# A change to a kernel

A Trainium2 kernel in Tile. Each change is traced through the code before it is run; then its result is given, and at the end why.

## The inputs

From the reference program:

~~~python
D_MODEL = 1024
BATCH = 1
SEQ = 1024
DEPTH = 1
SSM_WIDTH = D_MODEL // 4
SSM_GROUP = 16
SSM_GROUPS = SSM_WIDTH // SSM_GROUP
SSM_STATE = 64
RET_HEAD_DIM = 64
RET_WIDTH = D_MODEL // 4
RET_HEADS = RET_WIDTH // RET_HEAD_DIM
RET_CHUNK = 128
ATT_HEAD_DIM = 64
ATT_WIDTH = D_MODEL // 2
ATT_HEADS = ATT_WIDTH // ATT_HEAD_DIM
DILATED_BRANCHES = ((128, 1), (512, 4), (2048, 16))
ATT_BLOCK = 128
MIX_WIDTH = SSM_WIDTH + RET_WIDTH + ATT_WIDTH
IN_WIDTH = SSM_WIDTH + 4 * RET_WIDTH + 3 * ATT_WIDTH
D_FF = 4 * D_MODEL
DEEPNORM_ALPHA = (2 * DEPTH) ** 0.25
DEEPNORM_BETA = (8 * DEPTH) ** -0.25
LN_EPS = 1e-5
DT_MIN = 1e-3
DT_MAX = 1e-1
kernel_name = "hymba_s5_retnet_longnet_deepnorm"
_first_inputs = setup_inputs
_narrow_inputs = setup_inputs
~~~

The reference program's inputs, by name, type and shape:

~~~text
x: float32 [1, 1024, 1024]
w_in: float32 [1, 1024, 2816]
ssm_lambda_re: float32 [1, 16, 64]
ssm_lambda_im: float32 [1, 16, 64]
ssm_b_re: float32 [1, 16, 64, 16]
ssm_b_im: float32 [1, 16, 64, 16]
ssm_c_re: float32 [1, 16, 16, 64]
ssm_c_im: float32 [1, 16, 16, 64]
ssm_d: float32 [1, 256]
ssm_log_dt: float32 [1, 16]
ssm_w_glu: float32 [1, 256, 256]
ssm_b_glu: float32 [1, 256]
ssm_out_norm: float32 [1, 256]
ret_out_norm: float32 [1, 256]
attn_out_norm: float32 [1, 512]
w_out: float32 [1, 1024, 1024]
ln1_w: float32 [1, 1024]
ln1_b: float32 [1, 1024]
mlp_w1: float32 [1, 1024, 4096]
mlp_w2: float32 [1, 4096, 1024]
ln2_w: float32 [1, 1024]
ln2_b: float32 [1, 1024]
~~~

## The kernel

This version passes the check below. Parts that the changes do not touch are left out, as marked.

~~~python
import math
import types
from contextlib import ExitStack
import numpy as np
import concourse.bass as bass
import concourse.tile as tile
from concourse import mybir
from concourse._compat import with_exitstack
from concourse.masks import make_identity
F32 = mybir.dt.float32
F32R = mybir.dt.float32r
I32 = mybir.dt.int32
AF = mybir.ActivationFunctionType
ALU = mybir.AluOpType
PSUM = bass.MemoryType.PSUM
S = 1024
D = 1024
FF = 4096
NKT = D // 128
EPS = 1e-5
ALPHA = 2.0 ** 0.25
NH = 8
NU = 32
NQ = FF // 256
NF = 4
MORD = (0, 1, 2, 3)
SEQ = []
for _p in range(0, NH, 2):
    SEQ += [("far", _p, 0), ("far", _p + 1, 0), ("low", _p, 0), ("low", _p + 1, 0), ("low", _p, 1),
            ("low", _p + 1, 1), ("high", _p, 0), ("high", _p + 1, 0)]
XP = (4, 2, 1, 1, 1, 1, 1, 1)
LN1 = "DDDDAAAA"
LNF = "AAAADDD"
LNN = (1024,) * 5 + (512, 512)
LNW = (0,) * 6 + (512,)
LNB = (0,) * 7
TIE = 0.02
LAG = 2
DEPTH = 5
LOADW = 1
PICK = 2
NORMP = 0
ACTB = 0
JOBB = 15
VALA = 28
VALV = 4
WAG = "xb4.0"
JOBS = [("chunk", 768)] + [("tile", c + 128 * p) for p in range(2) for c in (512, 256)]
JOBS += [("chunk", 1024), ("tile", 0), ("tile", 128), ("chunk", 2304)]
JOBS += [("tile", c + 128 * p) for p in range(2) for c in (1280, 1792)] + [("chunk", 2560)]
JOBS += [("tile", c + 128 * p) for p in (2, 3) for c in (1280, 1792)]
# ... lines 52 to 54 left out
MAGIC = 12582912.0
NP = 532
TWO_PI = 2.0 * math.pi
PI_A = 6.28125
PI_B = float(np.float32(0.0019340515136718750))
PI_C = TWO_PI - PI_A - PI_B
GELU_C = math.sqrt(2.0 / math.pi)
RET_LG = [math.log(1.0 - 2.0 ** (-5.0 - h)) for h in range(4)]
# ... lines 63 to 69 left out
    for d, mult in ((384 + qi - x, lambda d: near(d) + far(d)), (128 + by_r - x[:, :256], near),
                    (4 * (128 + qi - x[:, :256]), far)):
# ... lines 72 to 85 left out
class Clock:
    LAT = {"pe": 0.2, "act": 0.14, "dve": 0.13, "pool": 0.1, "sp": 0.0}
    def __init__(self):
        self.t = {}
        self.writes = {}
        self.reads = {}
        self.avail = {}
        self.last = {}
        self.t["sp"] = 0.55
        self.queue, self.dma, self.lanes = 0.0, 0.0, [0.0] * 8
# ... lines 96 to 101 left out
        lo, p, n = ap.offset, 0, 1
# ... lines 103 to 111 left out
    def meet(a, b):
        if not (a[0] < b[1] and b[0] < a[1] and a[2] < b[3] and b[2] < a[3]):
            return False
        if a[4] == 0:
            a, b = b, a
        pitch, c0, c1 = a[4:]
        if pitch and b[4] == 0:
            b = b[:4] + (pitch, b[0] % pitch, b[0] % pitch + b[1] - b[0])
        return pitch == 0 or pitch != b[4] or b[6] > pitch or (c0 < b[6] and b[5] < c1)
    def ready(self, ins, outs=(), eng=None):
        r = 0.0
        for aps, books in ((ins, (self.writes,)), (outs, (self.writes, self.reads))):
            for ap in aps:
                name, s = self.span(ap)
                r = max(r, self.avail.get(name, 0.0))
                for book in books:
                    for d, t, e in book.get(name, ()):
                        if t > r and (aps is ins or e != eng) and self.meet(s, d):
                            r = t
        return r
    @staticmethod
    def shared(eng, ins, outs):
        if eng == "pool":
            return True
        big = [v for v in ins if int(np.prod(v.shape[1:])) > 2]
        wide = len(big) > 1 or (big and outs and int(np.prod(outs[0].shape[1:])) > 6)
        return eng == "dve" and bool(wide) and all(v.space != PSUM for v in ins + outs)
    def op(self, eng, cost, ins, outs):
        start = max(self.t.get(eng, 0.0), self.ready(ins, outs, eng))
        if self.shared(eng, ins, outs):
            start = max(start, self.t.get("port", 0.0))
            self.t["port"] = start + cost
        end = start + cost
        self.t[eng] = end
        self.note(ins, outs, end + self.LAT[eng], eng)
    def move(self, ins, outs, eng):
        if eng == "pool":
            self.op(eng, 1.0, ins, [])
            self.dma = max(self.dma, self.t[eng] + 0.65) + int(np.prod(outs[0].shape)) * 4 / 360e3
            return self.note(ins, outs, self.dma + 0.9, "dma")
        t = max(self.t["sp"], self.ready(ins, outs), self.lanes.pop(0))
        self.t["sp"] = t + 0.05
        dims = max(sum(k > 1 for _, k in v.ap) for v in ins + outs)
        self.queue = max(self.queue, t) + (0.475 if dims < 3 else 0.65)
        self.dma = max(self.dma, self.queue + 0.65) + int(np.prod(outs[0].shape)) * 4 / 360e3
        self.lanes.append(self.dma + 0.9)
        self.note(ins, outs, self.dma + 0.9, "dma")
    def note(self, ins, outs, end, eng):
        for aps, book in ((ins, self.reads), (outs, self.writes)):
            for ap in aps:
                name, s = self.span(ap)
                keep = [d for d in book.get(name, ()) if not (
                    s[0] <= d[0][0] and d[0][1] <= s[1] and s[2] <= d[0][2] and d[0][3] <= s[3]
                    and (s[4] == 0 or s[4:] == d[0][4:]) and (book is self.writes or d[2] == eng))]
                book[name] = keep + [(s, end, eng)]
                self.last[name] = max(self.last.get(name, 0.0), end)
@types.coroutine
def ask(what):
    yield what
class Engine:
    def __init__(self, eng, name, clock):
        self.eng, self.name, self.clock = eng, name, clock
# ... lines 174 to 205 left out
class Stream:
    def __init__(self, clock):
        self.clock = clock
        self.flags = set()
        self.parts = []
        self.room = {}
        self.hold = 0
    def add(self, rank, coro):
        part = [rank, coro, None]
        self.parts.append(part)
        self.step(part)
    def step(self, part):
        try:
            part[2] = part[1].send(None)
        except StopIteration:
            self.parts.remove(part)
    def start(self, part, blocked):
        kind, *w = part[2]
        c = self.clock
# ... lines 225 to 239 left out
    def run(self):
        while self.parts:
            self.parts.sort(key=lambda p: p[0])
            best, blocked = None, {}
            for part in self.parts:
                r = self.start(part, blocked)
                if r is not None and (best is None or r < best[0] - TIE):
                    best = (r, part)
            if best is None:
                raise RuntimeError("waiting for %s" % [(q[0], q[1].__qualname__, q[2][:2]) for q in self.parts])
            self.step(best[1])
async def when(w, early=0.0):
# ... lines 252 to 256 left out
def trunk_kernel(ctx: ExitStack, tc: tile.TileContext, t_in, out):
# ... lines 258 to 261 left out
    G = lambda n: t_in[n]
# ... lines 263 to 270 left out
    cst = ctx.enter_context(tc.tile_pool(name="cst", bufs=1))
    bigp = ctx.enter_context(tc.tile_pool(name="bigp", bufs=1))
    up = ctx.enter_context(tc.tile_pool(name="up", bufs=NU))
    hp = ctx.enter_context(tc.tile_pool(name="hp", bufs=4))
    sm = ctx.enter_context(tc.tile_pool(name="sm", bufs=2))
    pp = ctx.enter_context(tc.tile_pool(name="pp", bufs=8, space=PSUM))
    dram = ctx.enter_context(tc.tile_pool(name="dram", bufs=1, space=bass.MemoryType.DRAM))
    mix_d = dram.tile([8, 128, S], F32, name="mix_d")
    v_d = [dram.tile([S, 256], F32, name=f"v_d{p}") for p in range(4)]
    u_d = [dram.tile([128, 1024], F32, name=f"u_d{a}") for a in range(2)]
    ker_d = dram.tile([2, 16, 15, 128], F32, name="ker_d")
    x1_d = [dram.tile([128, D], F32, name=f"x1_d{t}") for t in range(8)]
    r_d = [[dram.tile([128, n, 2, 512], F32, name=f"r_d{i}_{j}") for i, n in enumerate((2, 1, 2, 2))]
           for j in range(NQ // 2)]
    st_ = Stream(clock)
    flag = st_.flags.add
    tags = {}
    async def take(pool_, shape, dt, tag, bufs, name, spare):
# ... lines 289 to 291 left out
        t = pool_.tile(list(shape), dt, tag=tag, bufs=bufs, name=name)
# ... lines 293 to 295 left out
    def free(*tiles):
        for t in tiles:
            if isinstance(t, (list, tuple)):
                free(*t)
            else:
                room = st_.room[tags.pop(t.tensor.name)]
                room[0] += 1
                room[1].append(clock.last[t.tensor.name])
    def U(shape, dt=F32, name="u", spare=2):
        return take(up, shape, dt, "u", NU, name, spare)
    async def Us(n, shape, dt=F32, name="u", spare=2):
        return [await U(shape, dt, name, spare) for _ in range(n)]
    def H(shape, dt=F32, name="h"):
        return take(hp, shape, dt, "h", 4, name, 0)
    def PM(shape=(128, 512), name="pm"):
        return take(pp, shape, F32, "main", 3, name, 0)
    def PS(shape=(128, 512), name="ps"):
        return take(pp, shape, F32, "side", 5, name, 0)
    def SM(shape, name, bufs=2):
        return take(sm, shape, F32, name, bufs, name, 0)
    def f(ap):
        return ap.bitcast(F32)
    async def tt(eng, o, a, b, op):
        await eng.tensor_tensor(out=o, in0=a, in1=b, op=op)
    async def stt(o, a, s, b, op0, op1):
        await dve.scalar_tensor_tensor(out=o, in0=a, scalar=s, in1=b, op0=op0, op1=op1)
    async def tsc(o, a, s1, s2, op0, op1):
        await dve.tensor_scalar(out=o, in0=a, scalar1=s1, scalar2=s2, op0=op0, op1=op1)
    M, A_, SUB = ALU.mult, ALU.add, ALU.subtract
    async def mm(ps, a, b, start, stop, open_=False):
        await ask(("op", "pe", [a, b], [ps]))
        nc.tensor.matmul(ps, a, b, start=start, stop=stop, skip_group_check=open_)
# ... lines 328 to 332 left out
        clock.op("pe", 0.107, [a, idn], [ps])
    async def mm3(ps, ah, al, bh, bl, first, last, open_=False):
        await mm(ps, ah, bh, first, open_, open_)
        await mm(ps, ah, bl, False, open_, open_)
        await mm(ps, al, bh, False, open_ or last, open_)
    ident = cst.tile([128, 128], F32, name="ident")
    make_identity(nc, ident)
    ones = cst.tile([128, 128], F32, name="ones")
    nc.gpsimd.memset(ones, 1.0)
    nhalf = cst.tile([128, 1], F32, name="nhalf")
    nc.gpsimd.memset(nhalf, -0.5)
    cols = cst.tile([128, 24], F32, name="cols")
    rss = cols[:, 0:8]
    retw, ssmw, bglu, attw = cols[:, 8:10], cols[:, 10:12], cols[:, 12:14], cols[:, 16:20]
    SQ = cst.tile([128, S], F32, name="SQ")
    async def w_dma(src, shape, spare=2):
        raw = await U(shape, name="wraw", spare=spare)
        await sp.dma_start(out=raw, in_=src)
        return raw
    async def sub_lo(lo, raw, hi, pick=PICK):
        await when([hi, raw])
        n = int(np.prod(lo.shape[1:]))
        t, r = clock.t, clock.ready([hi, raw], [lo])
        r = max(r, t.get("port", 0.0))
        late = max(t.get("dve", 0.0), r) + pick + 0.00104 * n > max(t.get("pool", 0.0), r) + 0.0021 * n
        await tt(pool if late else dve, lo, raw, f(hi), SUB)
    async def w_split(raw, shape, hi=None, lo=None):
        hi = await U(shape, F32R, "whi") if hi is None else hi
        await act.copy(hi, raw)
        lo = await U(shape, F32R, "wlo") if lo is None else lo
        await sub_lo(lo, raw, hi)
        free(raw)
        return hi, lo
    def kp_view(src):
        return src.rearrange("(k p) c -> p k c", p=128)
    XA = bigp.tile([128, NKT, S], F32R, tag="A", name="XA")
    XB = bigp.tile([128, NKT, S], F32R, tag="B", name="XB")
    async def split_half(src, a, hi, lo):
        ps = await PS((128, 4, 128), "ps_x")
        for i in range(4):
            k = 4 * a + i
            await tr(ps[:, i], src[:, k * 128:(k + 1) * 128], ident)
        await act.copy(hi, ps)
        await tt(dve, lo, ps, f(hi), SUB)
        free(ps)
    xts = {}
    async def load_x():
        for t in range(8):
            xts[t] = await U([128, NKT, 128], name="xt")
            for a in range(XP[t]):
                n = NKT // XP[t]
                k = slice(n * a, n * a + n)
                await sp.dma_start(out=xts[t][:, k], in_=x_t[t][:, k])
                flag(f"xload{t}.{a}")
                if t == 0:
                    await when(f"wload0.{a}")
            flag(f"xload{t}")
    async def split_x():
        for t in range(8):
            tok = slice(t * 128, (t + 1) * 128)
            for a in range(XP[t]):
                n = NKT // XP[t]
                k = slice(n * a, n * a + n)
                await when(f"xload{t}.{a}")
                await act.copy(XA[:, k, tok], xts[t][:, k])
                await sub_lo(XB[:, k, tok], xts[t][:, k], XA[:, k, tok], 0.0)
                flag(f"x{t}.{n * a}")
# ... lines 400 to 446 left out
    async def split_w():
        for j, (kind, _) in enumerate(JOBS):
            if j == 0:
# ... lines 450 to 452 left out
                for i in range(2):
                    await when(f"wload0.{2 * i}")
                    raw, (hi, lo) = wraw[0][i], whl[2 * i:2 * i + 2]
                    for k in range(0, 4, 2):
                        await when(f"wload0.{2 * i + k // 2}")
                        await act.copy(hi[:, k:k + 2], raw[:, k:k + 2])
                        await sub_lo(lo[:, k:k + 2], raw[:, k:k + 2], hi[:, k:k + 2], 0.0)
                        flag(f"w0.{4 * i + k}")
# ... lines 461 to 463 left out
            await when(f"job{j - 1}")
            wsplit[j] = [await w_split(w, w_shape[kind]) for w in wraw.pop(j)]
            flag(f"wsplit{j}")
    async def evacuate(j, groups, evac, name, queue):
# ... lines 468 to 478 left out
            def done(i, ps):
                sums.append(ps)
                flag(f"sum{j}.{i}")
# ... lines 482 to 485 left out
    T = {}
    async def ev_rv(tp, ps):
        if tp == 0:
            T["rv"] = await Us(2, [128, 4, 256], name="rv", spare=0)
        await act.copy(T["rv"][tp // 2][:, 2 * (tp % 2):2 * (tp % 2) + 2], ps)
        free(ps)
    async def ev_rg(tp, ps):
# ... lines 493 to 495 left out
        await act.activation(th, ps, AF.Tanh, scale=0.5)
        await stt(T["sg"][tp // 2][:, 2 * (tp % 2):2 * (tp % 2) + 2], th, 1.0, ps, A_, M)
        free(th, ps)
    def ev_rq(p):
        async def g(th, ps):
            if th == 0:
                T["rq", p], T["rqx", p] = await Us(2, [128, S], name="rq", spare=0)
            await act.copy(T["rq", p][:, th * 512:(th + 1) * 512], ps)
            await tt(dve, T["rqx", p][:, th * 512:(th + 1) * 512].rearrange("p (n q) -> p n q", q=128),
                     ps.rearrange("p (n q) -> p n q", q=128),
                     xiT[:, p:p + 1, :].to_broadcast([128, 4, 128]), M)
            free(ps)
        return g
    def ev_rk(p):
        async def g(th, ps):
            if th == 0:
                T["rk", p] = await U([128, S], name="rk", spare=0)
            await act.mul(T["rk", p][:, th * 512:(th + 1) * 512], ps, 0.125)
            free(ps)
        return g
# ... lines 516 to 531 left out
    def ev_av(c):
        async def g(tp, ps):
            if tp == 0:
                T["av", c] = await Us(2, [128, 4, 256], name="av", spare=0)
            await act.copy(T["av", c][tp // 2][:, 2 * (tp % 2):2 * (tp % 2) + 2], ps)
            free(ps)
        return g
    def ev_qk(p, kind, scale):
        async def g(th, ps):
            if th == 0:
                T[kind, p] = await U([128, S], name=kind, spare=0)
            await act.mul(T[kind, p][:, th * 512:(th + 1) * 512], ps, scale)
            free(ps)
        return g
# ... lines 546 to 549 left out
    def qk_jobs(p):
        return [(fm_groups, ev_qk(p, "aq", -0.125), None), (fm_groups, ev_qk(p, "ak", 1.0), f"qk{p}")]
    jobs += qk_jobs(0) + qk_jobs(1) + [(tm_groups, ev_av(1), "av1")] + qk_jobs(2) + qk_jobs(3)
    tabs = up.tile([128, 1024], F32, tag="u", bufs=NU, name="tabs")
# ... lines 554 to 560 left out
        await sp.dma_start(out=tabs, in_=G("c_tabs"))
    cuts = {}
    def carve(*shape, rows=128, keep=False):
        n = int(np.prod(shape))
        cut = cuts["k" if keep else "p"]
        if cut[1] % S + n > S:
            cut[1] += S - cut[1] % S
        v = cut[0][cut[1] // S][:rows, cut[1] % S:cut[1] % S + n]
        cut[1] += n
        names = "abcd"[:len(shape)]
        if len(shape) > 1:
            v = v.rearrange(f"p ({' '.join(names)}) -> p {' '.join(names)}", **dict(zip(names, shape)))
        return v
# ... lines 574 to 580 left out
    async def ssm_params():
        await when("xload7")
        small = await U([128, S], name="small")
        await sp.dma_start(out=small[:, 0:NP], in_=G("params"))
        await sp.dma_start(out=small[0:8, NP:NP + 258], in_=G("rates"))
# ... lines 586 to 606 left out
        ps = await PS((128, 3, 8), "ps_prm")
# ... lines 608 to 659 left out
        PR, PI = carve(9, 8), carve(9, 8)
# ... lines 661 to 703 left out
        QR, QI = carve(12, 8, keep=True), carve(12, 8, keep=True)
# ... lines 705 to 715 left out
        V = await Us(2, [128, 8, 8, 16], name="V", spare=0)
# ... lines 717 to 725 left out
        def pw(k):
            return (v[:, k].unsqueeze(2).to_broadcast([128, 8, 16]) for v in (PR, PI))
# ... lines 728 to 740 left out
        C = carve(2, 8, 16)
        ps = await PS((128, 2, 128), "ps_c")
# ... lines 743 to 756 left out
        for ri, src in enumerate((bbr, bbi)):
# ... lines 758 to 791 left out
    async def ssm():
        await when("prm")
        st_.hold = 3
        await when("u")
        VT, CA, Tz = T.pop("VT"), T.pop("CA"), T.pop("Tz")
        QR, QI = T.pop("Q")
        UT = [T.pop(("UT", a)) for a in range(2)]
        X = await Us(2, [128, 8, 16, 8], name="X", spare=0)
# ... lines 800 to 828 left out
        CR = [carve(8, 16, keep=True) for ri in range(2)]
# ... lines 830 to 852 left out
        st_.hold = 0
# ... lines 854 to 885 left out
        await sp.dma_start(out=wg, in_=kp_view(G("ssm_w_glu")[0]))
# ... lines 887 to 925 left out
        ps = await PS((128, 8, 64), "ps_rs")
# ... lines 927 to 933 left out
    async def retention():
# ... lines 935 to 938 left out
        R = await Us(2, [128, 4, 2, 128], name="R")
        for a in range(2):
            await pool.memset(R[a], 0.0)
        for np_ in range(4):
# ... lines 943 to 1007 left out
            await dve.tensor_scalar_add(rst, mv[:, :, :, 1], EPS)
            await tt(pool, rst, rst, nhalf.unsqueeze(2).to_broadcast([128, 2, 4]), ALU.pow)
            await when([rst])
            on = await H([128, 2, 256], name="on")
# ... lines 1012 to 1016 left out
            if sg is None:
                await when("rg")
                sg = T["sg"]
            await tt(pool, on, on, sg[np_ // 2][:, 2 * (np_ % 2):2 * (np_ % 2) + 2], M)
            await when([on])
            ps = await PS((128, 2, 256), "ps_rT")
            for k in range(2):
                for i in range(2):
                    await tr(ps[:, k, i * 128:(i + 1) * 128], on[:, i, k * 128:(k + 1) * 128], ident)
            free(on)
            yo = await H([128, 2, 256], name="yo")
# ... lines 1028 to 1037 left out
    def counted(key, n):
        count[key] = count.get(key, 0) + 1
        return count[key] == n
    async def stacks():
        for h in range(NH):
# ... lines 1043 to 1051 left out
            Qs = await U([128, S], F32R, "Qs")
            await act.copy(Qs[b], aq[b])
            KH = await U([128, S], F32R, "KH")
            await act.copy(KH[b], ak[b])
            await sub_lo(Qs[ob], aq[b], Qs[b])
            await dve.tensor_copy(KH[ob], f(KH[b]))
            KL = await U([128, S], F32R, "KL")
            await sub_lo(KL[b], ak[b], KH[b])
            await when([KL[b]])
            await act.copy(KL[ob], f(KL[b]))
            if e == 1:
                free(aq, ak)
            stk[h] = (Qs, KH, KL, bias)
            flag(f"stk{h}")
    async def values(p):
# ... lines 1067 to 1071 left out
        for a in range(2):
            V = await U([128, 4, 2, 2, 64], F32R, "v")
            hi, lo = (V[:, :, :, s_] for s_ in range(2))
            src = raw[a].rearrange("p t (h d) -> p t h d", h=4)[:, :, 2 * (p % 2):2 * (p % 2) + 2]
            await act.copy(hi, src)
            await sub_lo(lo, src, hi)
            if p % 2:
# ... lines 1079 to 1084 left out
        for a in range(2):
            W = await U([128, 4, 2, 2, 64], F32R, "w")
# ... lines 1087 to 1090 left out
    def scored(h):
        if counted(("sc", h), 3):
            Qs, KH, KL, bias = stk[h]
            free(Qs, KH, KL, bias)
            flag(f"sc{h}")
    async def far(i_, h):
        Qs, KH, KL, bias = stk[h]
        p, e = h // 2, h % 2
        if e == 0:
            T["stat", p] = None
            T["stat", p] = await SM([128, 4, 4, 2, 2], "stat")
            flag(f"stat{p}")
        await when(f"stat{p}")
        stat = T["stat", p]
        by_r = await U([128, 4, 4, 32], F32R, "by_r")
        await act.copy(by_r, Qs[:, 512:].rearrange("p (s a r) -> p s r a", s=4, r=4))
        P = await Us(2, [128, 4, 256], name="far")
        for y in (1, 0):
            s = P[y]
            for j in range(0, 4, 2):
# ... lines 1111 to 1116 left out
                for i, (q, k) in enumerate(qk):
                    await mm(ps[:, i], q, KH[:, k], i == 0, False)
                for i, (q, k) in enumerate(qk):
                    await mm(ps[:, i], q, KL[:, k], False, i == 1)
                for i in range(2):
                    await dve.tensor_tensor_reduce(
# ... lines 1123 to 1125 left out
        scored(h)
        free(by_r)
        for y in (1, 0):
            for j in range(4):
                await act.activation(P[y][:, j], P[y][:, j], AF.Exp, scale=-1.0, bias=stat[:, y, j, e, 0:1],
                                     accum_out=stat[:, y, j, e, 1:2])
        T["far", h] = P
        flag(f"val{i_}")
        if counted(("far", p), 2):
            st_.add(1.7, join(p))
    async def join(p):
        stat = T["stat", p]
        for i in range(4):
            for j in range(4):
                a, b = slice(32 * i, 32 * i + 32), slice(32 * j, 32 * j + 32)
                await act.copy(stat[b, 2, i], stat[a, 1, j])
                await dve.tensor_copy(stat[b, 3, i], stat[a, 0, j])
        await when([stat])
        both = stat.rearrange("p (o y) j e k -> p o (y j e) k", o=2)
        wk = await SM([128, 3, 16], "wk")
        tmp = await SM([128, 2, 16], "wk2")
        await tt(dve, wk[:, 0], both[:, 0, :, 0], both[:, 1, :, 0], ALU.min)
        await tt(dve, tmp, wk[:, 0:1].to_broadcast([128, 2, 16]), both[:, :, :, 0], SUB)
        await act.activation(tmp, tmp, AF.Exp)
        await tt(dve, wk[:, 1:3], tmp, both[:, :, :, 1], M)
        await tt(dve, wk[:, 1], wk[:, 1], wk[:, 2], A_)
        await dve.reciprocal(wk[:, 2], wk[:, 1])
        fac = await SM([128, 2, 4, 2], "fac")
        await tt(dve, fac.rearrange("p y j e -> p (y j e)"), tmp[:, 0], wk[:, 2], M)
        free(wk, tmp, stat)
        T["fac", p] = fac
        flag(f"fac{p}")
    async def high(i_, h):
        await when(f"fac{h // 2}")
        fac = T["fac", h // 2]
        P = T.pop(("far", h))
        await when(f"W{h // 2}")
        for y in range(2):
            for j in range(4):
                await dve.tensor_scalar_mul(P[y][:, j], P[y][:, j], fac[:, y, j, h % 2:h % 2 + 1])
        if counted(("fac", h // 2), 2):
            free(fac)
        pts = []
        st_.add(1.99 + 0.01 * i_, high_values(i_, h, pts))
        for g, tiles in enumerate((((0, 1), (1, 0), (2, 1), (3, 0)), ((1, 1), (2, 0), (3, 1), (0, 0)),
# ... lines 1171 to 1176 left out
            for i, (j, a) in enumerate(tiles):
                await tr(ps[:, i], src[:, j, 128 * a:128 * a + 128], ident)
            pt = await U([128, 2, 512], F32R, "pt", spare=0)
            psf = ps.rearrange("p a b -> p (a b)")
            await act.copy(pt[:, 0], psf)
            await tt(dve, pt[:, 1], psf, f(pt[:, 0]), SUB)
            free(ps)
# ... lines 1184 to 1188 left out
    async def high_values(i_, h, pts):
        p = h // 2
        V, W = T["V", p], T["W", p]
        po = None
        for g in range(4):
# ... lines 1194 to 1207 left out
            for n, (v, o, k) in enumerate(terms):
                v = v[:, h % 2].rearrange("p s d -> p (s d)")
                for s_ in range(2):
                    await mm(o, v, pt[:, s_, k], g == n == s_ == 0, g == 3 and n == 3 and s_ == 1)
            free(pt)
            flag(f"pv{i_}.{g}")
# ... lines 1214 to 1218 left out
    async def block(i_, h, m):
        Qs, KH, KL, bias = stk[h]
        Pn, hold = [], []
        for i in range(2):
# ... lines 1223 to 1232 left out
            ps = await PS(name="ps_s")
            await mm(ps[:, :n], Qs[:, q], KH[:, :n], True, False)
            await mm(ps[:, :n], Qs[:, q], KL[:, :n], False, True)
            off = (3 - qb) * 128
            await dve.tensor_tensor_reduce(out=s[:, :n], in0=ps[:, :n], in1=bias[:, off:off + n], scale=1.0,
# ... lines 1238 to 1241 left out
        for s, mn, n in Pn:
# ... lines 1243 to 1246 left out
            if NORMP and n % 256:
                await tt(pool, s[:, :n], s[:, :n], l[:, 1:2].to_broadcast([128, n]), M)
            else:
                await dve.tensor_scalar_mul(s[:, :n], s[:, :n], l[:, 1:2])
# ... lines 1251 to 1255 left out
        for kp in range(m + 1):
# ... lines 1257 to 1260 left out
            for i in range(2):
                for kb in range(2):
                    if kp == m and kb > i:
                        continue
                    c0 = 256 * kb + (0 if kp == m and kb else 128 * i)
                    await tr(ps[:, c0:c0 + 128], Pn[i][:, (2 * kp + kb) * 128:(2 * kp + kb + 1) * 128], ident)
            pt = await U([128, 2, 512], F32R, "pt", spare=0)
            w = 384 if kp == m else 512
            await act.copy(pt[:, 0, :w], ps[:, :w])
            await tt(dve, pt[:, 1, :w], ps[:, :w], f(pt[:, 0, :w]), SUB)
            free(ps)
# ... lines 1272 to 1275 left out
    async def block_values(i_, h, m, pts):
        p, e = h // 2, h % 2
        V = T["V", p]
# ... lines 1279 to 1296 left out
    async def mixed(h, po, c0, n, ms, classes=1):
# ... lines 1298 to 1334 left out
        await sp.dma_start(out=t, in_=G(name)[0:1].to_broadcast([128, D]))
        return t
    lnw, sts, stats = {}, {}, {}
    async def layer_norm(t, w, b_, last=None):
# ... lines 1339 to 1381 left out
    def big(tag, shape, name, dt=F32R):
        t = bigp.tile(shape, dt, tag=tag, name=name)
        clock.avail[t.tensor.name] = clock.last[bigs[tag].tensor.name]
        bigs[tag] = t
        return t
    x1 = []
    raws, hls, hs = {}, {}, {}
# ... lines 1389 to 1402 left out
    async def out_b_split(g):
        await when(f"mbl{2 - 2 * g}.0")
        B = big("B", [128, 8, D], "MB") if g else None
# ... lines 1406 to 1437 left out
    async def add_b(t, dh, g, ps, v):
# ... lines 1439 to 1442 left out
        else:
            await when(f"xb{t}.{dh}")
            if ACTB:
                sc = await H([128, 512], name="ossm")
                await act.activation(sc, ps, AF.Copy, scale=rss[:, t:t + 1])
                await tt(pool, v[:, c], v[:, c], sc, A_)
                free(sc)
            else:
# ... lines 1451 to 1453 left out
    WA = []
    async def out_a_load():
        await when(WAG)
        await when(f"val{VALA}")
        for k in range(4):
            if k >= 2:
                await when(f"wa{k - 2}")
            raws["wa", k] = await w_dma(w_out[(4 + k) * 128:(5 + k) * 128, :], [128, D], 4)
            flag(f"wal{k}")
    async def out_a_weights():
# ... lines 1464 to 1473 left out
    async def out_a_mix():
# ... lines 1475 to 1477 left out
        for j, m in enumerate(MORD):
# ... lines 1479 to 1483 left out
            hi, lo = await U([128, 4, 256], F32R, "mah"), await U([128, 4, 256], F32R, "mal")
            await act.copy(hi[:, 0:3], raw)
            await sub_lo(lo[:, 0:3], raw, hi[:, 0:3])
            free(raw)
            await when(f"sq3.{m}")
            mix = T["mix", 3]
            await act.copy(hi[:, 3], mix[:, q])
            await sub_lo(lo[:, 3], mix[:, q], hi[:, 3])
            if j == 3:
# ... lines 1493 to 1495 left out
            for i in range(2):
                await mm(psr[:, i, 0:2], SQ[:, (2 * m + i) * 128:(2 * m + i + 1) * 128], ones[:, 0:2], True, True)
            rt = await SM([128, 2], "rt", 4)
            await tsc(rt, psr[:, :, 0], 1.0 / 512, EPS, M, A_)
            free(psr)
            await tt(pool, rt, rt, nhalf.to_broadcast([128, 2]), ALU.pow)
            T["ma", m] = (hi, lo, rt)
            flag(f"ma{m}")
    XO = {}
    async def x_operands(t):
        tk = slice((t % 4) * 128, (t % 4 + 1) * 128)
        d0, d1 = slice(0, 512), slice(512, 1024)
        if t < 4:
# ... lines 1509 to 1512 left out
            for a, n in enumerate((1, 2)):
                await split_half(x1[t], a, XO["B"][:, a, 0, :, tk], XO["B"][:, a, 1, :, tk])
            flag(f"xop{t}")
            if counted("xo0", 4):
# ... lines 1517 to 1523 left out
        u, v = x1[t - 4], x1[t]
        t12 = await U([128, D], name="t12", spare=0)
        t34 = await U([128, D], name="t34", spare=0)
        await tt(dve, t12[:, d0], v[:, d0], u[:, d0], SUB)
        await tt(pool, t34[:, d0], v[:, d1], v[:, d0], SUB)
        await tt(dve, t12[:, d1], v[:, d1], t12[:, d0], SUB)
        await tt(pool, t34[:, d1], u[:, d1], t12[:, d1], SUB)
        free(u)
        if counted(("xv", t), 2):
            free(v)
        st_.add(-0.5 + 0.01 * t, x_sums(t, t12))
        for a, n in enumerate((7, 4)):
            await split_u(n, t34, a, tk)
        free(t34)
        xo_done(7, 4)
    def xo_done(*ns):
        for n in ns:
            if counted(("xo", n), 4):
                if n in (5, 6):
                    XO[n] = [(XO["A"][:, n - 5, 0, k], XO["A"][:, n - 5, 1, k]) for k in range(4)]
                else:
                    XO[n] = [(XO["u", n][k // 2][0][:, k % 2], XO["u", n][k // 2][1][:, k % 2]) for k in range(4)]
                flag(f"xo{n}")
    async def split_u(n, src, a, tk):
        if ("u", n) not in XO:
            XO["u", n] = []
            XO["u", n] = [(await U([128, 2, 512], F32R, "xoh", spare=0), await U([128, 2, 512], F32R, "xol", spare=0))
                          for _ in range(2)]
            flag(f"xou{n}")
        await when(f"xou{n}")
        await when([src])
        ps = await PS((128, 4, 128), "ps_x")
        for i in range(4):
            await tr(ps[:, i], src[:, (4 * a + i) * 128:(4 * a + i + 1) * 128], ident)
        for k2, (hi, _) in enumerate(XO["u", n]):
            await act.copy(hi[:, :, tk], ps[:, 2 * k2:2 * k2 + 2])
        await when([hi[:, :, tk]])
        for k2, (hi, lo) in enumerate(XO["u", n]):
            await tt(dve, lo[:, :, tk], ps[:, 2 * k2:2 * k2 + 2], f(hi[:, :, tk]), SUB)
        free(ps)
    async def x_last(t):
        await split_u(3, x1[t], 1, slice((t % 4) * 128, (t % 4 + 1) * 128))
        if counted(("xv", t), 2):
            free(x1[t])
        xo_done(3)
    async def x_sums(t, t12):
        tk = slice((t % 4) * 128, (t % 4 + 1) * 128)
        await when("normed")
        if "A" not in XO:
            XO["A"] = big("A", [128, 2, 2, 4, 512], "XOA")
        for a in (1, 0):
            await when([t12])
            await split_half(t12, a, XO["A"][:, a, 0, :, tk], XO["A"][:, a, 1, :, tk])
        free(t12)
        xo_done(5, 6)
    async def norm1(t):
        await layer_norm(t, lnw["ln1_w"], lnw["ln1_b"])
        await when([x1[t]])
        await sp.dma_start(out=x1_d[t], in_=x1[t])
        if counted("ln1", 8):
            free(lnw["ln1_w"], lnw["ln1_b"])
        st_.add(-0.5 + 0.01 * t, x_operands(t))
    async def out_a():
        for j, m in enumerate(MORD):
            await when(f"ma{m}")
            hi, lo, rt = T.pop(("ma", m))
            for i in range(2):
                t = 2 * m + i
# ... lines 1592 to 1612 left out
    UORD = (1, 6, 5, 7, 2, 4, 3)
    wop, su = {}, {}
    async def up_load():
        for q in range(NF):
            if q < 2:
                await when(f"ma{MORD[2 + q]}")
            else:
                await when(f"ue{q - 2}.1")
            raws["f", q] = await w_dma(w1_d[2 * q].rearrange("p (k c) -> p k c", k=2), [128, 2, 512], spare=4)
            flag(f"ulf{q}")
        for q in range(NQ):
# ... lines 1624 to 1627 left out
            else:
                await when(f"uq{q - 2}")
            raws["u", q] = [await w_dma(w1_d[2 * q + i].rearrange("p (k c) -> p k c", k=2), [128, 2, 512], spare=4)
                            for i in range(2)]
            flag(f"ul{q}")
    async def up_sums():
        for q in range(NQ):
            await when(f"ul{q}")
            wa, wb = raws["u", q]
            s1 = await U([128, 2, 512], name="ws", spare=3)
            s3 = await U([128, 2, 512], name="ws", spare=3)
            raws["us", q] = s1, s3
            await tt(dve, s1[:, 0], wb[:, 0], wb[:, 1], A_)
            await tt(dve, s1[:, 1], s1[:, 0], wa[:, 0], SUB)
            await tt(dve, s3[:, 0], wa[:, 0], wb[:, 0], SUB)
            await tt(dve, s3[:, 1], wa[:, 1], s1[:, 1], SUB)
            flag(f"us{q}")
    async def up_cast():
        for q in range(NF):
            await when(f"ulf{q}")
            for n in (1, 2):
                op = await U([128, 2, 512], F32R, "wop", spare=3)
                await act.copy(op[:, 0], raws["f", q][:, n - 1])
                st_.add(6.2, up_lo(q, n, op, raws["f", q][:, n - 1], ("uf", q), 2, lambda q=q: free(raws.pop(("f", q)))))
        for q in range(NQ):
            for n in UORD if q >= NF else [n for n in UORD if n not in (1, 2)]:
                await when(f"ul{q}" if n in (1, 2, 4) else f"us{q}")
                wa, wb = raws["u", q]
                s1, s3 = raws.get(("us", q), (None, None))
                src = {1: lambda: wa[:, 0], 2: lambda: wa[:, 1], 4: lambda: wb[:, 1], 5: lambda: s1[:, 0],
                       6: lambda: s1[:, 1], 7: lambda: s3[:, 0], 3: lambda: s3[:, 1]}[n]()
                op = await U([128, 2, 512], F32R, "wop", spare=3)
                await act.copy(op[:, 0], src)
                st_.add(6.2, up_lo(q, n, op, src, ("uw", q), 7 if q >= NF else 5,
                                   lambda q=q: free(raws.pop(("u", q)), raws.pop(("us", q)))))
    async def up_lo(q, n, op, src, key, total, last):
        await when([op[:, 0]])
        await tt(dve, op[:, 1], src, f(op[:, 0]), SUB)
        wop[q, n] = op
# ... lines 1667 to 1669 left out
    async def product(q, n, ps, first):
# ... lines 1671 to 1673 left out
        for k in range(4):
            w = slice(k * 128, (k + 1) * 128)
            await mm3(ps, op[:, 0, w], op[:, 1, w], *XO[n][k], first and k == 0, k == 3, True)
        free(op)
        st_.add(1, up_evac(q, n))
    async def up_mm(q, part):
        for n in part:
            if n in (1, 6, 5):
                su[q, "ps", n] = await (PM() if n == 1 else PS())
                await product(q, n, su[q, "ps", n], True)
            else:
                await when(f"ue{q}.{ {7: 6, 2: 1, 4: 7, 3: 7}[n] }")
                await product(q, n, su[q, "ps", {7: 6, 2: 1, 4: 6, 3: 5}[n]], False)
    async def up_evac(q, n):
        a, b, c = (su.get((q, "ps", i)) for i in (1, 6, 5))
        if n == 1:
            su[q, "a"] = await U([128, 2, 512], name="sa", spare=0)
            await act.copy(su[q, "a"][:, 0], a)
            flag(f"ue{q}.1")
            return
# ... lines 1694 to 1732 left out
        await sp.dma_start(out=d[0][:, 0], in_=sa[:, 1])
        await sp.dma_start(out=d[0][:, 1], in_=sb[:, 1])
        await sp.dma_start(out=d[1], in_=rb[:, 1:2])
# ... lines 1736 to 1743 left out
        await sp.dma_start(out=d[2], in_=s1)
        await sp.dma_start(out=d[3], in_=s3)
        free(s1, s3)
        flag(f"rd{q}")
    DORD = (1, 5, 6, 3, 2, 7, 4)
    ROP = {1: (0, 0), 2: (0, 1), 4: (1, 0), 5: (2, 0), 6: (2, 1), 7: (3, 0), 3: (3, 1)}
    NJ = NQ // 2
    NL = 4
    K = {}
    dop = {}
    async def down_load():
        K["t"] = None
        for i, n in enumerate(DORD):
            for j in range(NJ):
                if i == 0:
                    await when(f"uq{NQ - 1}" if j > 0 else f"uq{NQ - 2}")
                    await when(f"rd{2 * j + 1}")
                ahead = i * NJ + j - (2 if i < 5 else NL)
                if ahead >= 0:
                    await when(f"dn{ahead // NJ}.{ahead % NJ}")
                if i == 0 and j == 0:
                    await when("bfree")
                    K["t"] = big("B", [128, NJ, 2, 512], "K", F32)
                ri, rk = ROP[n]
                r = await U([128, 2, 512], name="rraw", spare=4)
                await sp.dma_start(out=r, in_=r_d[j][ri][:, rk])
                blk = {1: (0,), 5: (1,), 6: (3,), 3: (3,), 7: (3, 1), 2: (2,), 4: (2,)}[n]
                ws = []
                for b_ in blk:
                    w = K["t"][:, j] if n == 1 else await U([128, 2, 512], name="wraw", spare=4)
                    await sp.dma_start(out=w, in_=w2_d[b_, j].rearrange("p (a c) -> p a c", a=2))
                    ws.append(w)
                raws["d", n, j] = r, ws
                flag(f"dl{n}.{j}")
    async def down_split():
        for n in DORD:
            for j in range(NJ):
                await when(f"dl{n}.{j}")
                r, ws = raws.pop(("d", n, j))
                k = K["t"][:, j]
                src = ws[0]
                if n in (5, 6, 4):
                    await tt(dve, k, ws[0], k, SUB)
                    free(ws)
                    src, ws = k, []
                elif n == 7:
                    await tt(dve, ws[0], ws[0], ws[1], SUB)
                    free(ws.pop())
                if n == 1:
                    ws = []
                out = []
                for v in (r, src):
                    hi = await U([128, 2, 512], F32R, "doh", spare=2)
                    await act.copy(hi, v)
                    lo = await U([128, 2, 512], F32R, "dol", spare=2)
                    await when([hi])
                    await tt(dve, lo, v, f(hi), SUB)
# ... lines 1801 to 1815 left out
        def put(c):
            return sp.dma_start(out=out_d[t * 128:(t + 1) * 128, c], in_=x1[t][:, c])
# ... lines 1818 to 1837 left out
    async def down():
        a = [await (PM() if s_ < 3 else PS(name="pm")) for s_ in range(4)]
        b = [await PS() for s_ in range(4)]
        before = {6: 1, 3: 5, 2: 3, 7: 6, 4: 7}
        for n in DORD:
            ps = a if n in (1, 6, 7, 4) else b
            late = NJ - NL if n == DORD[-1] else NJ
            for j in range(late):
# ... lines 1846 to 1848 left out
                for s_ in range(4):
# ... lines 1850 to 1852 left out
                    for e in range(2):
                        await mm3(ps[s_], rh[:, e, tk], rl[:, e, tk], wh[:, e], wl[:, e],
                                  n in (1, 5, 2) and j == 0 and e == 0, j == NJ - 1 and e == 1, True)
                    if j == NJ - 1:
                        st_.add(0, down_evac(n, s_, ps[s_]))
                free(dop.pop((n, j)))
            for s_ in range(4 if late < NJ else 0):
                tk = slice(s_ * 128, (s_ + 1) * 128)
                for j in range(late, NJ):
                    await when(f"ds{n}.{j}")
                    rh, rl, wh, wl = dop[n, j]
                    for e in range(2):
                        await mm3(ps[s_], rh[:, e, tk], rl[:, e, tk], wh[:, e], wl[:, e], False, j == NJ - 1 and e == 1, True)
                st_.add(0, down_evac(n, s_, ps[s_]))
    async def mlp():
# ... lines 1868 to 1881 left out
    for rank, part in ((-2, load_x()), (-1.9, load_w()), (-1.5, split_x()), (-1.8, load_tabs()),
                       (0, retention()), (1, ssm()), (1.5, stacks()), *((1.6 + 0.01 * p, values(p)) for p in range(4)), (1.7, attention()),
                       (1.2, ssm_params()), (1.55, split_w()), (10, dense(jobs)),
                       (2.9, load_x1()), (3, out_b_load(1)), (1.56, out_b_split(1)), (3.05, out_b_load(0)), (1.57, out_b_split(0)), (3.2, out_a_load()), (3.3, out_a_weights()),
                       (3.4, out_a_mix()), (11, out_b(0)), (10.5, out_b(1)), (9, out_a()), (6.1, up_load()), (6.15, up_sums()), (6.2, up_cast()), (6.1, down_load()), (6.2, down_split()), (6.05, load_x2()), (12, mlp())):
        st_.add(rank, part)
    st_.run()
_INS = ["x", "ssm_w_glu", "w_out", "ln1_w", "ln1_b", "ln2_w", "ln2_b"]
def host_arrays(inputs):
    src = {n: np.ascontiguousarray(inputs[n]) for n in _INS}
# ... lines 1892 to 1917 left out
def kernel(**inputs):
# ... lines 1919 to 1922 left out
    for n, a in host_arrays({n: np.asarray(a) for n, a in inputs.items()}).items():
        arrays["in_" + n] = a
        t_in[n] = nc.dram_tensor("in_" + n, a.shape, mybir.dt.from_np(a.dtype), kind="ExternalInput").ap()
    out = nc.dram_tensor("out_0", (1, S, D), F32, kind="ExternalOutput").ap()
# ... lines 1927 to 1931 left out
~~~

## The check

Each version is built for the chip and then run in the instruction-level simulator with its race detector on. The run must end, and the outputs must be finite and agree with the reference within bounds. A version can fail by a data race, a semaphore race, a deadlock, NaN or inf, wrong values, a read of memory that it has not written, or a refusal by the build. The simulator fills memory that was never written with NaN and refuses most reads of bytes that still belong to an earlier tile. Tile gives a tile its slot at its first write; tiles of one tag take their slots in the order in which the code first writes them, while other ready work may be reordered; a deadlock over slots is found when the kernel is built.

## Change 1, to the kernel above

~~~diff
--- before.py
+++ after.py
@@ -33,7 +33,7 @@
 LNF = "AAAADDD"
 LNN = (1024,) * 5 + (512, 512)
 LNW = (0,) * 6 + (512,)
-LNB = (0,) * 7
+LNB = (1024,) * 4 + (0,) * 3
 TIE = 0.02
 LAG = 2
 DEPTH = 5
@@ -345,6 +345,8 @@
     rss = cols[:, 0:8]
     retw, ssmw, bglu, attw = cols[:, 8:10], cols[:, 10:12], cols[:, 12:14], cols[:, 16:20]
     SQ = cst.tile([128, S], F32, name="SQ")
+    negid = cst.tile([128, 128], F32R, name="negid")
+    nc.vector.tensor_scalar_mul(negid, ident, -1.0)
     async def w_dma(src, shape, spare=2):
         raw = await U(shape, name="wraw", spare=spare)
         await sp.dma_start(out=raw, in_=src)
@@ -367,13 +369,17 @@
         return src.rearrange("(k p) c -> p k c", p=128)
     XA = bigp.tile([128, NKT, S], F32R, tag="A", name="XA")
     XB = bigp.tile([128, NKT, S], F32R, tag="B", name="XB")
-    async def split_half(src, a, hi, lo):
+    async def split_half(src, a, hi, lo, by_pe=False):
         ps = await PS((128, 4, 128), "ps_x")
         for i in range(4):
             k = 4 * a + i
             await tr(ps[:, i], src[:, k * 128:(k + 1) * 128], ident)
         await act.copy(hi, ps)
-        await tt(dve, lo, ps, f(hi), SUB)
+        if by_pe:
+            await mm(ps, negid, hi, False, True, True)
+            await act.copy(lo, ps)
+        else:
+            await tt(dve, lo, ps, f(hi), SUB)
         free(ps)
     xts = {}
     async def load_x():
@@ -1138,20 +1144,26 @@
         for i in range(4):
             for j in range(4):
                 a, b = slice(32 * i, 32 * i + 32), slice(32 * j, 32 * j + 32)
-                await act.copy(stat[b, 2, i], stat[a, 1, j])
-                await dve.tensor_copy(stat[b, 3, i], stat[a, 0, j])
+                await act.copy(stat[b, 2:4, i], stat[a, 0:2, j])
         await when([stat])
-        both = stat.rearrange("p (o y) j e k -> p o (y j e) k", o=2)
         wk = await SM([128, 3, 16], "wk")
         tmp = await SM([128, 2, 16], "wk2")
-        await tt(dve, wk[:, 0], both[:, 0, :, 0], both[:, 1, :, 0], ALU.min)
-        await tt(dve, tmp, wk[:, 0:1].to_broadcast([128, 2, 16]), both[:, :, :, 0], SUB)
+        part = lambda y, k: stat[:, y, :, :, k].rearrange("p j e -> p (j e)")
+        half = lambda v, y: v[:, 8 * y:8 * y + 8]
+        own = stat[:, 0:2].rearrange("p y j e k -> p (y j e) k")
+        for y in range(2):
+            await tt(pool, half(wk[:, 0], y), part(y, 0), part(3 - y, 0), ALU.min)
+        await tt(pool, tmp[:, 0], wk[:, 0], own[:, :, 0], SUB)
+        for y in range(2):
+            await tt(pool, half(tmp[:, 1], y), half(wk[:, 0], y), part(3 - y, 0), SUB)
         await act.activation(tmp, tmp, AF.Exp)
-        await tt(dve, wk[:, 1:3], tmp, both[:, :, :, 1], M)
-        await tt(dve, wk[:, 1], wk[:, 1], wk[:, 2], A_)
+        await tt(pool, wk[:, 1], tmp[:, 0], own[:, :, 1], M)
+        for y in range(2):
+            await tt(pool, half(wk[:, 2], y), half(tmp[:, 1], y), part(3 - y, 1), M)
+        await tt(pool, wk[:, 1], wk[:, 1], wk[:, 2], A_)
         await dve.reciprocal(wk[:, 2], wk[:, 1])
         fac = await SM([128, 2, 4, 2], "fac")
-        await tt(dve, fac.rearrange("p y j e -> p (y j e)"), tmp[:, 0], wk[:, 2], M)
+        await tt(pool, fac.rearrange("p y j e -> p (y j e)"), tmp[:, 0], wk[:, 2], M)
         free(wk, tmp, stat)
         T["fac", p] = fac
         flag(f"fac{p}")
@@ -1573,7 +1585,7 @@
             XO["A"] = big("A", [128, 2, 2, 4, 512], "XOA")
         for a in (1, 0):
             await when([t12])
-            await split_half(t12, a, XO["A"][:, a, 0, :, tk], XO["A"][:, a, 1, :, tk])
+            await split_half(t12, a, XO["A"][:, a, 0, :, tk], XO["A"][:, a, 1, :, tk], True)
         free(t12)
         xo_done(5, 6)
     async def norm1(t):
@@ -1648,7 +1660,7 @@
             for n in (1, 2):
                 op = await U([128, 2, 512], F32R, "wop", spare=3)
                 await act.copy(op[:, 0], raws["f", q][:, n - 1])
-                st_.add(6.2, up_lo(q, n, op, raws["f", q][:, n - 1], ("uf", q), 2, lambda q=q: free(raws.pop(("f", q)))))
+                st_.add(-3, up_lo(q, n, op, raws["f", q][:, n - 1], ("uf", q), 2, lambda q=q: free(raws.pop(("f", q)))))
         for q in range(NQ):
             for n in UORD if q >= NF else [n for n in UORD if n not in (1, 2)]:
                 await when(f"ul{q}" if n in (1, 2, 4) else f"us{q}")
@@ -1767,7 +1779,7 @@
                 ri, rk = ROP[n]
                 r = await U([128, 2, 512], name="rraw", spare=4)
                 await sp.dma_start(out=r, in_=r_d[j][ri][:, rk])
-                blk = {1: (0,), 5: (1,), 6: (3,), 3: (3,), 7: (3, 1), 2: (2,), 4: (2,)}[n]
+                blk = {1: (0,), 5: (1,), 6: (3,), 3: (3, 2), 7: (3, 1), 2: (2,), 4: ()}[n]
                 ws = []
                 for b_ in blk:
                     w = K["t"][:, j] if n == 1 else await U([128, 2, 512], name="wraw", spare=4)
@@ -1781,8 +1793,11 @@
                 await when(f"dl{n}.{j}")
                 r, ws = raws.pop(("d", n, j))
                 k = K["t"][:, j]
-                src = ws[0]
-                if n in (5, 6, 4):
+                src = ws[0] if ws else k
+                if n == 3:
+                    await tt(dve, k, ws[1], k, SUB)
+                    free(ws.pop())
+                if n in (5, 6):
                     await tt(dve, k, ws[0], k, SUB)
                     free(ws)
                     src, ws = k, []
~~~

### Trace

1. The diff, hunk by hunk.
   - `LNB` becomes `(1024,) * 4 + (0,) * 3`; it still has seven entries.
   - `negid` is new: `cst`, [128,128] F32R, 512 bytes per partition, written by VectorE from `ident`.
   - `split_half` gains `by_pe`, which uses one "side" PSUM bank `ps`, `negid`, `hi` and `lo`.
   - `join` takes 16 ScalarE copies instead of 16 on ScalarE and 16 on VectorE, and its small arithmetic moves to GpSimd on `stat`, `wk`, `tmp` and `fac`.
   - `x_sums` passes `True`, so products 5 and 6 take the new path.
   - `up_cast` gives `up_lo` rank -3 for q < NF.
   - In `down_load` and `down_split`, W2 for `K` is loaded and subtracted at n = 3 instead of n = 4.

2. `LNB`. Its use inside `layer_norm` is left out. The neighbouring `LNN` holds 1024 and `LNW` holds 0 and 512, so both values are column counts of a kind already present. No printed line shows a fault.

3. `negid`. `make_identity(nc, ident)` comes earlier in the code, so the RAW dependency is tracked. Values 0 and -1 survive any F32R rounding. VectorE writing SBUF is legal. The tile is never freed, and it is written before any `split_half` runs.

4. `join`, slots. The shape of `stat` is [128, 4 y, 4 j, 2 e, 2 k]. Before: slot 2 received y = 1 and slot 3 received y = 0. Now `stat[b, 2:4, i]` takes `stat[a, 0:2, j]`, so slot 2 receives y = 0 and slot 3 receives y = 1. Is the partner still the opposite y? `part(3 - y, 0)` gives slot 3 (from y = 1) for y = 0 and slot 2 (from y = 0) for y = 1. The pairing is the old one.

5. `join`, arithmetic. `half(v, 0)` is columns 0 to 7 and `half(v, 1)` is 8 to 15, so `wk[:, 0]` is full before `tmp[:, 0]` reads it. `own` flattens y, j, e with strides 16, 4, 2, which merge into 16 entries of step 2. `part(y, k)` merges j and e (strides 4 and 2) into 8 entries. `tmp[:, 0]` and both halves of `tmp[:, 1]` are written before the `Exp`. `wk[:, 1]` and `wk[:, 2]` are complete before the add. All operands are SBUF, so GpSimd may touch them, and each core stays on its own partitions. The cross-engine edges are tracked per tile. This hunk closes.

6. `up_lo` at rank -3. It allocates nothing: it waits for `op[:, 0]`, subtracts into `op[:, 1]`, and posts `wop[q, n]`. The first flags are still needed by `product`. Rank changes only the selection order among ready parts, so the part asks for no new flag.

7. `down_split`. With `DORD` = (1, 5, 6, 3, 2, 7, 4), k runs W0, then W1-W0, then W3-W1+W0. At n = 3 `ws` = [W3, W2], `src` = W3, and k becomes W2-W3+W1-W0. `ws.pop()` frees W2 and leaves W3. At n = 2 and 7, k is untouched. At n = 4 `ws` is empty and `src = k`; before, k was W2 - (W3-W1+W0), the same value. The n = 6 reads of k come earlier in the code than the n = 3 overwrite, so the WAR is tracked. Slots: n = 3 now takes one `rraw` and two `wraw`, the size n = 7 already takes; n = 4 takes one fewer. Nothing printed shows slots running short.

8. `split_half` with `by_pe`, operands. `ps` is [128, 4, 128] fp32, that is 2048 bytes, one whole bank. Stationary `negid` is [128, 128] F32R and moving `hi` is [128, 4, 128] F32R, so the product is 512 columns of -hi. TensorE reads SBUF and writes PSUM, as it must. The ScalarE read of `ps` for `hi` precedes the matmul, which also reads `hi`, so the bank accesses are ordered. The last argument `True` of `mm` is `open_`, which sets `skip_group_check`, so the group check is skipped for this matmul.

9. The question is what `await mm(ps, negid, hi, False, True, True)` adds to. With `start=False` each column accumulates only where its written-bit is set, and overwrites where it is clear. The Trainium skill's PSUM page says a matmul with the first flag clears the bits over the whole 2 KiB bank in the quadrants written, leaving data alone, and then sets bits only for its own columns.

10. The four transposes are `await tr(ps[:, i], src[:, k * 128:(k + 1) * 128], ident)`. The body of `tr` is left out, but the call carries no flag, so i = 0 to 3 are treated alike. Could they all go without the first flag? Then an fp32 transpose into a recycled "side" bank, whose bits an earlier matmul such as `ps_s` left set, would add to old data; the unchanged path reads `ps` directly and would be wrong. So each one starts afresh. The same page describes four transposes packed in one bank, all with the first flag, as harmless precisely because nothing accumulates.

11. Is the clear really bank-wide here rather than only over the output? `far` issues `mm(ps[:, i], q, KH[:, k], i == 0, False)`: only i = 0 has the flag, and i = 1 relies on its columns having been cleared by the first one. The passing kernel depends on the bank-wide rule.

12. Run by hand, all four quadrants. Transpose i = 0: bits set on columns 0–127. i = 1: bank cleared, bits on 128–255. i = 2: bits on 256–383 only. i = 3: bits on 384–511 only. The data of all 512 columns is intact, so `act.copy(hi, ps)` is right. Then the matmul: columns 384–511 hold x - hi, as intended. Columns 0–383 have clear bits and are overwritten with -hi. `act.copy(lo, ps)` therefore stores lo = -hi for three of four 128-row blocks.

13. Consequence. `XO["A"][:, a, 1, 0:3, tk]` is -hi for a = 1 and 0 and all four values of t. In `product`, `mm3(ps, op..., *XO[n][k], ...)` adds ah·bh + ah·bl + al·bh. For k = 0, 1, 2 the first two cancel and leave al·hi, the tiny correction. Products 5 and 6 lose about three quarters of their sum. They feed the up projection through `up_evac`, so the MLP and the output move by far more than rounding. All values stay finite, and no byte is unwritten.

14. Weighing. The `join` and `down` rearrangements reproduce the old values, and no deadlock, race or illegal operand appears in the printed lines. The accumulation onto transposes is met on every schedule, because TensorE writes land in issue order. The remaining doubt is the unseen body of `tr` and how the simulator marks bits after a transpose. The forecast is finite but wrong outputs from `split_half(..., True)`.

Verdict before the run: it gives wrong values (chance of passing: 14 in 100).

### Result

The version was refused by the build.

~~~text
AssertionError: tensor_tensor on nc.gpsimd: min with in0 dt.float32, in1 dt.float32 and out dt.float32 has no Pool-engine datapath: with a floating-point out the Pool engine runs only pow, or add, subtract and mult on floating-point inputs (neuron-cc: NCC_IBIR766 "the Pool engine only supports pow/add/subtract/mult for float TensorTensor", or NCC_IXCG966 / NCC_IXCG083 when in0 is a 32- or 64-bit integer); use nc.vector.tensor_tensor
  line 219, in step: part[2] = part[1].send(None)
  line 1155, in join: await tt(pool, half(wk[:, 0], y), part(y, 0), part(3 - y, 0), ALU.min)
  line 319, in tt: await eng.tensor_tensor(out=o, in0=a, in1=b, op=op)
  line 199, in call: fn(*a, **kw)
~~~

## Trying a fix

The message refuses a `tensor_tensor` on `nc.gpsimd` whose operation is min with float32 inputs and output: with a floating-point output the Pool engine runs only pow, add, subtract and mult. Its line 1155 is the first `tt` in `join`, reached through `tt` at 319. Change 1 moved that line from `dve` to `pool` and kept `ALU.min`. Step 5 of the trace checked memory and partitions, not the operation. The repair has to supply both halves of the minimum in `wk[:, 0]` from an engine that has min, which the message names: `nc.vector`. The other operations that `join` moved to `pool` are `SUB`, `M` and `A_`, all in the list, and the printed `ALU.pow` calls are allowed too. Only this line needs another engine.

~~~diff
--- before.py
+++ after.py
@@ -1153,5 +1153,5 @@
         own = stat[:, 0:2].rearrange("p y j e k -> p (y j e) k")
         for y in range(2):
-            await tt(pool, half(wk[:, 0], y), part(y, 0), part(3 - y, 0), ALU.min)
+            await tt(dve, half(wk[:, 0], y), part(y, 0), part(3 - y, 0), ALU.min)
         await tt(pool, tmp[:, 0], wk[:, 0], own[:, :, 0], SUB)
         for y in range(2):
~~~

VectorE ran this min before the change, and Tile orders the GpSimd reads of `wk[:, 0]` after both writes, so the refusal should go. No tile is added. The larger risk is the fault the build never reached: steps 9 to 13 find that each later transpose in `split_half` clears the bank's written-bits, leaving -hi in three quarters of `lo`. That rests on the unseen body of `tr`. Wrong values are the likelier result. Chance of passing: 24 in 100.

The patched version was refused by the build.

~~~text
ValueError: Not enough space for pool "sm" with 2.625 kb per partition, max_allocated=0 in MemoryType.SB. There was 2.21875 kb per partition left
  Pool allocated at kernel.py:275
  line 1943, in kernel: trunk_kernel(tc, t_in, out)
~~~

### A second try, on top of the first

The first cause was right and its patch held: the min refusal is gone, and a fault it hid shows. Pool `sm` needs 2.625 kb per partition and 2.21875 kb is left, so 0.40625 kb is missing. The change added `negid` to `cst`: 128 times 4 bytes, 0.5 kb. Without it 2.71875 kb is left, which holds `sm` with 0.09375 kb over. The repair has to do the PE subtraction without a new tile. The `lo` slice is still unused there, so it can carry -hi as moving operand, with `ident` stationary, both read as F32. The patch also mends steps 9 to 13: each product follows its own block's transpose, before the next one clears the bank's bits. Shrinking `ones` or `SQ` would rest on left-out uses.

~~~diff
--- before.py
+++ after.py
@@ -346,6 +346,4 @@
     retw, ssmw, bglu, attw = cols[:, 8:10], cols[:, 10:12], cols[:, 12:14], cols[:, 16:20]
     SQ = cst.tile([128, S], F32, name="SQ")
-    negid = cst.tile([128, 128], F32R, name="negid")
-    nc.vector.tensor_scalar_mul(negid, ident, -1.0)
     async def w_dma(src, shape, spare=2):
         raw = await U(shape, name="wraw", spare=spare)
@@ -375,9 +373,12 @@
             k = 4 * a + i
             await tr(ps[:, i], src[:, k * 128:(k + 1) * 128], ident)
-        await act.copy(hi, ps)
+            if by_pe:
+                await act.copy(hi[:, i], ps[:, i])
+                await act.mul(lo[:, i], f(hi[:, i]), -1.0)
+                await mm(ps[:, i], ident, f(lo[:, i]), False, True, True)
         if by_pe:
-            await mm(ps, negid, hi, False, True, True)
             await act.copy(lo, ps)
         else:
+            await act.copy(hi, ps)
             await tt(dve, lo, ps, f(hi), SUB)
         free(ps)
~~~

`cst` returns to its old size, so `sm` fits. Each block's transpose sets its 128 columns' bits, the product with `ident` adds -hi there, and later transposes leave that data alone; the last copy then stores x - hi. The risks are the left-out body of `tr`, how its bits are marked, an F32 product added onto a transpose, and slots in `up` under the changed schedule. Success is somewhat likelier than failure. Chance of passing: 62 in 100.

The patched version passed the check.

The run confirms that building now gets past both refusals and that the outputs agree; the patched version was not run on a chip. The patch cures both faults of the build. It keeps the subtraction on TensorE but gives up `negid`, the F32R operands, and the single product and copy for four blocks. The order of transpose and product was not tested alone; its need rests on the left-out body of `tr`, so steps 9 to 13 stay unproven.

## Why change 1 failed

Two faults stopped the build, one behind the other. The first is an operation without a datapath. By the first message, the Pool engine runs only pow, or add, subtract and mult on floating-point inputs, when the output is floating point. `tt` passes its operation straight to `eng.tensor_tensor`, and `stat` and `wk` come from `SM`, whose dtype is `F32`. Before the change the min stood on `dve`, so the rule did not apply to it.

The second is space. Each tile of `cst` takes its bytes in every partition for the whole kernel, and the pools share what SBUF has. The second message gives what was left, less than `sm` needs. Before the change there was no `negid`, and its bytes are more than the shortfall. The patched version forms -hi in `lo`, memory that is already allocated, and uses `ident`, which exists already.

On a chip. The build refuses this version, so no program exists and nothing reaches a chip.

The trace in hindsight. The verdict named the wrong failure. Step 5 closed `join` with "All operands are SBUF, so GpSimd may touch them", checking memory space and partitions but not whether Pool has each ALU operation. The printed code gave a hint: every other printed call on `pool` through `tt` uses SUB, M, `A_` or `ALU.pow`, and the only min had stood on `dve`. The limit itself is stated by the message.

Step 1 counted the 512 bytes per partition of `negid`, but neither step 3 nor step 14 weighs them against the space that is free. The printed lines do not give the free space, so that overflow could be suspected from them but not computed.

The slot swap of step 4 and the sums of step 7 recount correctly, and the patched version keeps both rearrangements and passes.

Steps 9 to 13 named a fault in the accumulating matmul over four transposes. No run met it: the build stopped both times before the simulator, and the patched version had already changed that order. The results neither confirm nor refute it.

To carry over. When a change moves a floating-point `tensor_tensor` from VectorE to the Pool engine, check each call's ALU operation as well as its memory: by the message, only pow, add, subtract and mult are accepted there, so a min is refused. When a change adds a permanent tile, weigh its bytes per partition against what is free, and look first for memory that is already allocated.
